# Transformer layer: three attention mixers, output projection, squared-ReLU MLP, norms

A Trainium2 kernel in Tile, and a series of changes to it. Each change is traced through the code, then its result is given.

Phase one projects the normalised input with `gemm_block` and runs three mixers as software pipelines, storing results in the DRAM tensors `dmix`. Phase two computes the output projection and both MLP layers as Strassen products: seven products fill banks `X`, `Y` and `Z`, and in `row_group` the vector engine adds them into eight `acc` tiles; the MLP-up pass collects them in two `ot` tiles. Each factor is split into a rounded high part and a remainder (`sh`/`sl`, `whi`/`wlo`), and three matmuls combine the parts. `places` lists the pools from which `new_op` takes two operand slots, and `will_free` returns a pool to the end of that list. A PSUM tile of 512 fp32 columns is one bank; the Trainium skill's PSUM page counts eight banks per partition, and the code gives four to `pg` and four to `pz`.

## The inputs

The reference program's inputs, by name, type and shape:

~~~text
x: float32 [1, 512, 2048]
norm_mix: float32 [1, 2048]
w_in: float32 [1, 2048, 5136]
swa_sinks: float32 [1, 12]
rel_bias: float32 [32, 12]
gla_gate_w: float32 [1, 16, 384]
gla_gate_b: float32 [1, 384]
gla_norm: float32 [1, 192]
swa_out_norm: float32 [1, 768]
sb_out_norm: float32 [1, 512]
w_out: float32 [1, 2048, 2048]
norm_mlp: float32 [1, 2048]
w_mlp_in: float32 [1, 2048, 8192]
w_mlp_out: float32 [1, 8192, 2048]
norm_final: float32 [2048]
~~~

## The kernel

This version passes the check below. Parts that the changes do not touch are left out, as marked.

~~~python
import math
from contextlib import ExitStack, nullcontext
import numpy as np
import concourse.bass as bass
import concourse.tile as tile
from concourse import mybir
from concourse._compat import with_exitstack
F32 = mybir.dt.float32
F32R = mybir.dt.float32r
BF16 = mybir.dt.bfloat16
I32 = mybir.dt.int32
AF = mybir.ActivationFunctionType
ALU = mybir.AluOpType
AX = mybir.AxisListType
P = 128
SEQ = 512
NT = SEQ // P
DM = 2048
DFF = 8192
HD = 64
SWA_H = 12
SWA_KV = 4
GLA_H = 4
DK = 96
DV = 192
LR = 16
SB_H = 8
EPS = 1e-6
NEG = -1e30
O_AQ, O_AK, O_AV = 0, 768, 1024
O_BQ, O_BK, O_BV, O_BR, O_LR = 1280, 1664, 2048, 2816, 3584
O_CQ, O_CK, O_CV = 3600, 4112, 4624
# ... lines 33 to 54 left out
def trunk(ctx, tc, x, norm_mix, w_in, sinks, rel_bias, gate_w, gate_b, gla_norm,
          swa_norm, sb_norm, w_out, norm_mlp, w1, w2, norm_final, hconst, honehot, out):
    nc = tc.nc
    V, S, G, T = nc.vector, nc.scalar, nc.gpsimd, nc.tensor
    S.preload_act_table_set("natural_log_exp_and_others")
    cst = ctx.enter_context(tc.tile_pool(name="cst", bufs=1))
    wp = ctx.enter_context(tc.tile_pool(name="wp", bufs=2))
    tp4 = ctx.enter_context(tc.tile_pool(name="tp4", bufs=4))
    sm = ctx.enter_context(tc.tile_pool(name="sm", bufs=4))
    dp = ctx.enter_context(tc.tile_pool(name="dp", bufs=1, space=bass.MemoryType.DRAM))
    pg = ctx.enter_context(tc.tile_pool(name="pg", bufs=4, space=bass.MemoryType.PSUM))
    pz = ctx.enter_context(tc.tile_pool(name="pz", bufs=4, space=bass.MemoryType.PSUM))
    def bcast(src, n, parts=P):
        return src.rearrange("(o n) -> o n", o=1).broadcast_to([parts, n])
    ident = cst.tile([P, P], F32, name="ident")
    nc.sync.dma_start(ident, hconst[:, 0:P])
    mhalf = cst.tile([P, 4], F32, name="mhalf")
    V.memset(mhalf, -0.5)
    def rsqrt_mean(ss, n, width):
        v = sm.tile([P, n], F32, tag=f"v{n}", name="v")
        V.tensor_scalar(out=v, in0=ss, scalar1=1.0 / width, scalar2=EPS, op0=ALU.mult, op1=ALU.add)
        r = sm.tile([P, n], F32, tag=f"r{n}", name="r")
        G.tensor_tensor(out=r, in0=v, in1=mhalf[:, :n], op=ALU.pow)
        return r
    def split_psum(ps_ap, hi_ap, lo_ap):
        S.activation(hi_ap, ps_ap, AF.Copy)
        V.tensor_tensor(out=lo_ap, in0=ps_ap, in1=hi_ap.bitcast(F32), op=ALU.subtract)
    def weights(segs, first=True):
        parts = []
        with tc.high_priority() if first else nullcontext():
            raw = wp.tile([P, 4, 512], F32, tag="raw", name="raw", bufs=2)
# ... lines 86 to 90 left out
            for half in range(2):
                part = raw[:, 2 * half : 2 * half + 2]
                hi = wp.tile([P, 2, 512], F32R, tag="whi", name="whi", bufs=3)
                lo = wp.tile([P, 2, 512], F32R, tag="wlo", name="wlo", bufs=3)
                S.activation(hi, part, AF.Copy)
                V.tensor_tensor(out=lo, in0=part, in1=hi.bitcast(F32), op=ALU.subtract)
                parts.append((hi, lo))
        return parts
    def products(ps, stat, mov, first, last):
        (sh, sl), (mh, ml) = stat, mov
        T.matmul(ps, lhsT=sh, rhs=mh, start=first, stop=False)
        T.matmul(ps, lhsT=sh, rhs=ml, start=False, stop=False)
        T.matmul(ps, lhsT=sl, rhs=mh, start=False, stop=last)
    def gemm_block(groups, acts, orient, evac, ahead=None):
        banks = []
        ng = len(groups)
        for gi, segs in enumerate(groups):
            wt = ahead(gi) if ahead else weights(segs)
            ah, al = acts[gi]
            for j in range(4):
                if gi == 0:
                    banks.append(pg.tile([P, 512], F32, tag="acc", name="acc"))
                js = slice(j * P, (j + 1) * P)
                for k in range(4):
# ... lines 115 to 118 left out
                    if orient == "A":
                        products(banks[j], (ah[:, k, js], al[:, k, js]), (wh[:, kk], wl[:, kk]), first, last)
                    else:
                        products(banks[j], (wh[:, kk, js], wl[:, kk, js]), (ah[:, k], al[:, k]), first, last)
                if gi == ng - 1:
                    evac(j, banks[j])
    ph1 = ExitStack()
    hp = ph1.enter_context(tc.tile_pool(name="hp", bufs=4, side="right"))
    p0 = ph1.enter_context(tc.tile_pool(name="p0", bufs=1))
    ps = ph1.enter_context(tc.tile_pool(name="ps", bufs=1))
    p1 = ph1.enter_context(tc.tile_pool(name="p1", bufs=1))
    def new_h(name):
        return (hp.tile([P, 4, 512], F32R, tag="hh", name=name + "h"),
                hp.tile([P, 4, 512], F32R, tag="hl", name=name + "l"))
    def t4k(name, shape):
        return tp4.tile(list(shape), F32, tag="t", name=name)
    def sa(name, shape=(P, 512), dt=F32):
        return ps.tile(list(shape), dt, tag="sa", name=name, bufs=6)
    def sb(name, shape=(P, 384), dt=F32):
        return p0.tile(list(shape), dt, tag="sb", name=name, bufs=6)
    def own(tag, bufs, name, shape=(P, 512), dt=F32):
        pool = ps if tag in ("raw2", "qkh", "v", "bias") else p0 if tag == "bqk" else p1
        return pool.tile(list(shape), dt, tag=tag, name=name, bufs=bufs)
    def raw2(name):
        return own("raw2", 3, name)
    def qkh(name, shape=(P, 512), dt=F32):
        return own("qkh", 6, name, shape, dt)
    def stage(name):
        return own("stage", 3, name)
    def values(name):
        return own("v", 2, name, (P, NT, HD))
    def junk():
        return tp4.tile([P, 512], BF16, tag="junk", name="junk", bufs=2)
    def kgroups(cols):
        return [[w_in[g * 512 : (g + 1) * 512, a:b] for a, b in cols] for g in range(4)]
    gT = cst.tile([P, 16], F32, name="gT")
    nc.sync.dma_start(gT, norm_mix)
    hT = [new_h(f"hT{q}") for q in range(4)]
    ssq = sm.tile([P, NT, 4], F32, tag="ssq", name="ssq")
    cv_groups = kgroups([(O_CV, O_CV + 512)])
    cv_weights = {}
    for q in range(4):
        xs = []
        for t in range(NT):
            xt = [raw2] * 3 + [qkh] * 6 + [stage] * 3 + [sa] * 4
            xt = xt[4 * q + t]("xt")
            nc.sync.dma_start(xt, x[t * P : (t + 1) * P, q * 512 : (q + 1) * 512])
            xs.append(xt)
        if q < 2:
            cv_weights[q] = weights(cv_groups[q], False)
        for a in range(4):
            tp = pz.tile([P, 512], F32, tag="z", name="tp")
            for t in range(NT):
                T.transpose(out=tp[:, t * P : (t + 1) * P], in_=xs[t][:, a * P : (a + 1) * P], identity=ident)
            g = gT[:, 4 * q + a : 4 * q + a + 1]
            S.activation(hT[q][0][:, a], tp, AF.Copy, scale=g)
            V.scalar_tensor_tensor(out=hT[q][1][:, a], in0=tp, scalar=g, in1=hT[q][0][:, a].bitcast(F32),
                                   op0=ALU.mult, op1=ALU.subtract)
        for t in range(NT):
            S.activation(junk(), xs[t], AF.Square, accum_out=ssq[:, t, q : q + 1])
    ss4 = sm.tile([P, NT], F32, tag="ss4", name="ss4")
    V.reduce_sum(ss4, ssq, axis=AX.X)
    rt = cst.tile([P, NT], F32, name="rt")
    V.tensor_copy(rt, rsqrt_mean(ss4, NT, DM))
    R = p1.tile([P, SEQ], F32, name="R")
    ones = p1.tile([P, P], F32, name="ones")
    V.memset(ones, 1.0)
    def spread_rows():
        rp_ = pz.tile([P, 512], F32, tag="z", name="rps")
        for t in range(NT):
            diag = sb("diag", (P, P))
            V.tensor_scalar_mul(diag, ident, rt[:, t : t + 1])
            T.matmul(rp_[:, t * P : (t + 1) * P], lhsT=ones, rhs=diag, start=True, stop=True)
        V.tensor_copy(R, rp_)
    dmix = {k: dp.tile([SEQ, w], F32, name=f"dmix{k}") for k, w in ((1536, 512), (0, 512), (512, 256), (768, 256), (1024, 512))}
    ev = [0]
    def scale_out(dst, src, scale):
        ev[0] += 1
        if ev[0] % 2:
            S.activation(dst, src, AF.Copy, scale=scale)
        else:
            V.tensor_scalar_mul(dst, src, scale)
    def copy_out(dst, src):
        ev[0] += 1
        if ev[0] % 2:
            S.copy(dst, src)
        else:
            V.tensor_copy(dst, src)
    def ev_rows(dst):
        def f(j, ps):
            tl = stage("rows")
            scale_out(tl, ps, rt[:, j : j + 1])
            nc.sync.dma_start(dst(j), tl)
        return f
    def ev_cols(dst):
        def f(j, ps):
            tl = stage("cols")
            V.tensor_tensor(out=tl, in0=ps, in1=R, op=ALU.mult)
            nc.sync.dma_start(dst[j], tl)
        return f
    def pipeline(items, stages, between=None):
        state = [dict() for _ in items]
        for step in range(len(items) + len(stages) - 1):
            if between and step in between:
                between[step]()
            for si in range(len(stages) - 1, -1, -1):
                k = step - si
                if 0 <= k < len(items):
                    stages[si](state[k], *items[k])
    QS = HD ** -0.5
    dcv = dp.tile([SEQ, 512], F32, name="dcv")
    dcq, dck = ([dp.tile([P, SEQ], F32, name=f"{n}{j}") for j in range(4)] for n in ("dcq", "dck"))
    def cv_ahead(gi):
        return cv_weights[gi] if gi in cv_weights else weights(cv_groups[gi])
    gemm_block(cv_groups, hT, "A", ev_rows(lambda j: dcv[j * P : (j + 1) * P]), cv_ahead)
    spread_rows()
    con = p1.tile([P, 2 * P + 2], F32, name="con")
# ... lines 236 to 241 left out
    identb = p0.tile([P, P], BF16, name="identb")
    negb = p0.tile([P, P], BF16, name="negb")
    V.tensor_copy(identb, ident)
    V.tensor_copy(negb, negf)
    sinkb = ps.tile([P, SWA_H], F32, name="sinkb")
    nc.sync.dma_start(sinkb, bcast(sinks, SWA_H))
    ggla = p1.tile([P, DV], F32, name="ggla")
    nc.sync.dma_start(ggla, bcast(gla_norm, DV))
    gw2 = p1.tile([33, 384], F32, name="gw2")
# ... lines 251 to 253 left out
    rb = p1.tile([33, SWA_H], F32, name="rb")
# ... lines 255 to 258 left out
    bps = pz.tile([P, 512], F32, tag="z", name="bps")
# ... lines 260 to 262 left out
    bdram = dp.tile([SWA_H, P, 384], F32, name="bdram")
# ... lines 264 to 266 left out
    def twice(src):
        raw = raw2("raw2")
        for u in range(2):
            nc.sync.dma_start(raw[u * HD : (u + 1) * HD], src)
        return raw
    def split_q(raw):
        qh = qkh("qh", dt=F32R)
        S.activation(qh, raw, AF.Copy, scale=QS)
        hi = slice(HD, P)
        V.scalar_tensor_tensor(out=qh[hi], in0=raw[hi], scalar=QS, in1=qh[hi].bitcast(F32),
                               op0=ALU.mult, op1=ALU.subtract)
        return qh
    def split_k(raw):
        kh = qkh("kh", dt=F32R)
        kl = qkh("kl", (HD, 512), F32R)
        S.activation(kh, raw, AF.Copy)
        V.tensor_tensor(out=kl, in0=raw[:HD], in1=kh[:HD].bitcast(F32), op=ALU.subtract)
        return kh, kl
    def qk(z, qh, qs, k, ks, last=True):
        kh, kl = k
        T.matmul(z, lhsT=qh[:, qs], rhs=kh[:, ks], start=True, stop=False, skip_group_check=True)
        T.matmul(z, lhsT=qh[:HD, qs], rhs=kl[:, ks], start=False, stop=last, skip_group_check=True)
    hd, oC = {}, {}
    oc = [t4k("oc", (P, 2, 512)) for _ in range(2)]
    def sb_load(st, h, i):
        if i == 0:
            rows = slice(h % 2 * HD, h % 2 * HD + HD)
            v = values("cv")
            hd[h] = [twice(dcq[h // 2][rows]), twice(dck[h // 2][rows]), v]
            nc.sync.dma_start(v, dcv[:, h * HD : (h + 1) * HD].rearrange("(j p) d -> p j d", p=P))
    def sb_split(st, h, i):
        if i == 0:
            q, k, v = hd[h]
            hd[h] = split_q(q), split_k(k), v
    def sb_logits(st, h, i):
        n = (i + 1) * P
        m = max(n, 256)
        z = st["z"] = pz.tile([P, 512], F32, tag="z", name="z")
        qh, k, _ = hd[h]
        qk(z[:, :m], qh, slice(i * P, n), k, slice(0, m), False)
        T.matmul(z[:, i * P : n], lhsT=identb, rhs=negb, start=False, stop=True, skip_group_check=True)
        e = st["e"] = sa("e")
        S.activation(e[:, :n], z[:, :n], AF.Abs)
        S.activation(e[:, :n], e[:, :n], AF.Exp, scale=-1.0)
        S.activation(e[:, :n], e[:, :n], AF.Ln, bias=1.0)
    def sb_weights(st, h, i):
        n = (i + 1) * P
        z, e = st["z"], st["e"]
        V.scalar_tensor_tensor(out=e[:, :n], in0=z[:, :n], scalar=0.0, in1=e[:, :n], op0=ALU.max, op1=ALU.add)
        c = st["c"] = sa("c")
        rev = slice(n - 1, None, -1)
        V.tensor_tensor_scan(out=c[:, rev], data0=e[:, rev], data1=e[:, rev],
                             initial=0.0, op0=ALU.add, op1=ALU.bypass)
        V.tensor_tensor(out=c[:, :n], in0=z[:, :n], in1=c[:, :n], op=ALU.subtract)
        S.activation(c[:, :n], c[:, :n], AF.Exp)
    def sb_transpose(st, h, i):
        n = (i + 1) * P
        tp = pz.tile([P, 512], F32, tag="z", name="wtp")
        for j in range(i + 1):
            T.transpose(out=tp[:, j * P : (j + 1) * P], in_=st["c"][:, j * P : (j + 1) * P], identity=ident)
        wT = st["wT"] = sa("wT")
        copy_out(wT[:, :n], tp[:, :n])
    def sb_values(st, h, i):
        u = h % 2
        if i == 0 and u == 0:
            oC[h // 2] = pz.tile([P, 512], F32, tag="z", name="oC")
        o = oC[h // 2]
        c = i * P + u * HD
        for j in range(i + 1):
            T.matmul(o[:, c : c + HD], lhsT=st["wT"][:, j * P : (j + 1) * P], rhs=hd[h][2][:, j],
                     start=(i == 0 and u == 0 and j == 0), stop=(i == NT - 1 and u == 1 and j == i),
                     skip_group_check=True)
        if u == 1 and i == NT - 1:
            for a in range(2):
# ... lines 341 to 346 left out
    ss = sm.tile([P, NT], F32, tag="ss4", name="ss4")
# ... lines 348 to 354 left out
    dsil = [dp.tile([P, 768], F32, name=f"dsil{t}") for t in range(NT)]
    dav = dp.tile([SEQ, 256], F32, name="dav")
    def silu_rows(j, ps, c0):
        n = ps.shape[1]
        b, e = own("bqk", 3, "br", (P, 384))[:, :n], own("bv", 3, "sil", (P, 384))[:, :n]
        V.tensor_scalar_mul(b, ps, rt[:, j : j + 1])
        S.activation(e, b, AF.Abs)
        S.activation(e, e, AF.Exp, scale=-1.0)
        S.activation(e, e, AF.Ln, bias=1.0)
        V.scalar_tensor_tensor(out=e, in0=b, scalar=0.0, in1=e, op0=ALU.min, op1=ALU.subtract)
        S.activation(e, e, AF.Exp)
        V.tensor_tensor(out=e, in0=b, in1=e, op=ALU.mult)
        nc.sync.dma_start(dsil[j][:, c0 : c0 + n], e)
    def ev_avr(j, ps):
        a = own("avst", 1, "av", (P, 256))
        S.activation(a, ps[:, :256], AF.Copy, scale=rt[:, j : j + 1])
        nc.sync.dma_start(dav[j * P : (j + 1) * P], a)
        silu_rows(j, ps[:, 256:], 0)
    gemm_block(kgroups([(O_AV, O_AV + 256), (O_BR, O_BR + 256)]), hT, "A", ev_avr)
    def ev_br(j, ps):
        for u in range(2):
            silu_rows(j, ps[:, u * 256 : (u + 1) * 256], 256 + u * 256)
    gemm_block(kgroups([(O_BR + 256, O_BR + 768)]), hT, "A", ev_br)
    lraw = sa("lraw", (P, 16, LR))
# ... lines 379 to 381 left out
    V.tensor_tensor(out=lsp[:, :, LR:], in0=lraw, in1=lsp[:, :, 0:LR].bitcast(F32), op=ALU.subtract)
    lps = pz.tile([P, 512], F32, tag="z", name="lps")
    for k in range(16):
        ah, al = hT[k // 4]
        T.matmul(lps[: 2 * LR], lhsT=lsp[:, k], rhs=ah[:, k % 4], start=(k == 0), stop=False)
        T.matmul(lps[: 2 * LR], lhsT=lsp[:, k], rhs=al[:, k % 4], start=False, stop=(k == 15))
    blr = p0.tile([33, 512], F32, tag="blr", name="blr")
    V.memset(blr[32:33], 1.0)
    V.tensor_tensor(out=blr[0:32], in0=lps[0:32], in1=R[0:32], op=ALU.mult)
    dbc = [[dp.tile([P, 512], F32, name=f"dbc{i}{t}") for t in range(NT)] for i in range(3)]
    def b_block(i):
        gemm_block(kgroups([(O_BQ + i * 512, O_BQ + (i + 1) * 512)]), hT, "A", ev_rows(lambda j: dbc[i][j]))
    b_block(0)
    b_block(1)
    def b_rows(tag, name, t, c0):
        tl = own(tag, 3, name, (P, 384))
        a = 0
        while a < 384:
            i, c = divmod(c0 + a, 512)
            n = min(384 - a, 512 - c)
            nc.sync.dma_start(tl[:, a : a + n], dbc[i][t][:, c : c + n])
            a += n
        return tl
    trim = tri.bitcast(I32).rearrange("p (o q) -> p o q", o=1).broadcast_to([P, 4, P])
    gst = [None]
    def gl_load(st, t):
        st["bq"], st["bk"] = b_rows("bqk", "bq", t, 0), b_rows("bqk", "bk", t, 384)
    def gl_gates(st, t):
        ts = slice(t * P, (t + 1) * P)
        zp = pz.tile([P, 512], F32, tag="z", name="gate")
        T.matmul(zp[:, :384], lhsT=blr[:, ts], rhs=gw2, start=True, stop=True)
        g = sb("g")
        S.activation(g, zp[:, :384], AF.Abs)
        S.activation(g, g, AF.Exp, scale=-1.0)
        S.activation(g, g, AF.Ln, bias=1.0)
        V.scalar_tensor_tensor(out=g, in0=zp[:, :384], scalar=0.0, in1=g, op0=ALU.min, op1=ALU.subtract)
        V.tensor_scalar(out=g, in0=g, scalar1=1.0 / 16.0, scalar2=-1.0, op0=ALU.mult, op1=ALU.max)
        bp = pz.tile([P, 512], F32, tag="z", name="bcum")
        T.matmul(bp[:, :384], lhsT=tri, rhs=g, start=True, stop=True)
        qd, ki, ke = st["qd"], st["ki"], st["ke"] = sb("qd"), sb("ki"), sb("ke")
        S.activation(qd, bp[:, :384], AF.Exp)
# ... lines 423 to 425 left out
        lp = pz.tile([P, 512], F32, tag="z", name="blater")
        T.matmul(lp[:, :384], lhsT=later, rhs=g, start=True, stop=True)
        for h in range(GLA_H):
            T.matmul(lp[:DK, 384 + 2 * h : 386 + 2 * h], lhsT=g[:, h * DK : (h + 1) * DK], rhs=ind, start=True, stop=True)
        S.activation(ke, lp[:, :384], AF.Exp)
        dec = st["dec"] = sm.tile([P, 8], F32, tag="dec", name="dec")
        S.activation(dec[:DK], lp[:DK, 384:392], AF.Exp)
        G.tensor_tensor(out=ke, in0=st["bk"], in1=ke, op=ALU.mult)
    def gl_scores(st, t):
        if t:
            load_v(st, t)
        for nm in ("qd", "ki"):
            tp = pz.tile([P, 512], F32, tag="z", name="gtp")
# ... lines 439 to 442 left out
        sp = pz.tile([P, 512], F32, tag="z", name="sp")
# ... lines 444 to 449 left out
    def load_v(st, t):
        st["bv"] = b_rows("bv", "bva", t, 768), b_rows("bv", "bvb", t, 1152)
    def gl_values(st, t):
# ... lines 453 to 456 left out
        for c in range(2):
# ... lines 458 to 462 left out
            new = tp4.tile([DK, 768], F32, tag="t1", name="st", bufs=2)
            for pr, vt in enumerate(st["bv"]):
                dsp = pz.tile([P, 512], F32, tag="z", name="dsp")
# ... lines 466 to 479 left out
        ssb = sm.tile([P, GLA_H], F32, tag="ssb", name="ssb")
        ob = []
        for pr, vt in enumerate(st["bv"]):
            o = pz.tile([P, 512], F32, tag="z", name="oB")
# ... lines 484 to 503 left out
    def gl_out(st, t):
        ts = slice(t * P, (t + 1) * P)
        for h in range(GLA_H):
            a = st["ob"][h // 2][:, h % 2 * DV : h % 2 * DV + DV]
            V.scalar_tensor_tensor(out=a, in0=a, scalar=st["r"][:, h : h + 1], in1=ggla, op0=ALU.mult, op1=ALU.mult)
        for pr in range(2):
            a = st["ob"][pr]
            G.tensor_tensor(out=a, in0=a, in1=st["sil"][:, pr * 384 : (pr + 1) * 384], op=ALU.mult)
        nc.sync.dma_start(dmix[768][ts], st["ob"][0][:, :256])
        nc.sync.dma_start(dmix[1024][ts, :128], st["ob"][0][:, 256:])
        nc.sync.dma_start(dmix[1024][ts, 128:], st["ob"][1])
    pipeline([(t,) for t in range(NT)], [gl_load, gl_gates, gl_scores, gl_values, gl_out],
             {3: lambda: b_block(2)})
    daqk = [[dp.tile([P, SEQ], F32, name=f"daqk{half}{j}") for j in range(4)] for half in range(2)]
    def aqk_block(half):
        gemm_block(kgroups([(O_AQ + 384 * half, O_AQ + 384 * half + 384), (O_AK + 128 * half, O_AK + 128 * half + 128)]),
                   hT, "W", ev_cols(daqk[half]))
# ... lines 521 to 523 left out
    def sw_load(st, h, ip):
# ... lines 525 to 528 left out
        if h % 3 == 0:
            v = values("av")
            kv[g] = [twice(blk[3][g % 2 * HD : (g % 2 + 1) * HD]), v]
            nc.sync.dma_start(v, dav[:, g * HD : (g + 1) * HD].rearrange("(j p) d -> p j d", p=P))
        bias = own("bias", 2, "bias", (P, 256))
        bsrc = bdram[h]
        nc.sync.dma_start(bias, bass.AP(bsrc.tensor, bsrc.offset + P - 1, [[383, P], [1, 256]]))
        qb[h] = [twice(blk[h % 6 // 2][h % 2 * HD : (h % 2 + 1) * HD]), bias]
    def sw_split(st, h, ip):
        if ip:
            return
        g = h // 3
        if h % 3 == 0:
            kv[g][0] = split_k(kv[g][0])
        qb[h][0] = split_q(qb[h][0])
    def sw_logits(st, h, ip):
        if h % 2 == 0 and ip == 0:
            sw[h // 2] = [sm.tile([P, NT, 2], F32, tag=n, name=n, bufs=3) for n in ("mx", "nm", "den")]
        mx, nm, den = sw[h // 2]
        qh, bias = qb[h]
        z = pz.tile([P, 512], F32, tag="z", name="z")
        L = st["L"] = sa("L")
# ... lines 551 to 554 left out
        for u in range(2):
            i = 2 * ip + u
            n = 256 if i else P
            us = slice(u * 256, u * 256 + n)
            V.tensor_tensor_reduce(out=L[:, us], in0=z[:, us], in1=bias[:, 256 - n :], scale=1.0,
                                   scalar=sinkb[:, h : h + 1], op0=ALU.add, op1=ALU.max,
                                   accum_out=mx[:, i, h % 2 : h % 2 + 1])
        ii = slice(2 * ip, 2 * ip + 2)
        V.tensor_scalar_mul(nm[:, ii, h % 2], mx[:, ii, h % 2], -1.0)
    def sw_probs(st, h, ip):
        mx, nm, den = sw[h // 2]
        hu = slice(h % 2, h % 2 + 1)
        for u in range(2):
            i = 2 * ip + u
            us = slice(u * 256, u * 256 + (256 if i else P))
            S.activation(st["L"][:, us], st["L"][:, us], AF.Exp, bias=nm[:, i, hu], accum_out=den[:, i, hu])
    def sw_transpose(st, h, ip):
        tp = pz.tile([P, 512], F32, tag="z", name="ptp")
        pT = st["pT"] = sa("pT")
        for u in range(2):
            for j in range(2 if ip + u else 1):
                s = u * 256 + j * P
                T.transpose(out=tp[:, s : s + P], in_=st["L"][:, s : s + P], identity=ident)
        if ip:
            copy_out(pT, tp)
        else:
            copy_out(pT[:, :P], tp[:, :P])
            copy_out(pT[:, 256:], tp[:, 256:])
    def sw_values(st, h, ip):
        hu, hq = h % 2, h // 2
        if hu == 0 and ip == 0:
            oA[hq] = pz.tile([P, 512], F32, tag="z", name="oA")
        o = oA[hq]
        v = kv[h // 3][1]
        for u in range(2):
            i = 2 * ip + u
            c = i * P + hu * HD
            for j in range(2 if i else 1):
                s = u * 256 + j * P
                T.matmul(o[:, c : c + HD], lhsT=st["pT"][:, s : s + P], rhs=v[:, max(i - 1, 0) + j],
                         start=(hu == 0 and i == 0 and j == 0), stop=(hu == 1 and i == NT - 1 and j == 1),
                         skip_group_check=True)
        if hu == 0 or ip == 0:
            return
        mx, nm, den = sw[hq]
        es = sm.tile([P, NT, 2], F32, tag="es", name="es")
# ... lines 601 to 609 left out
    pipeline([(h, ip) for h in range(SWA_H) for ip in range(2)],
             [sw_load, sw_split, sw_logits, sw_probs, sw_transpose, sw_values],
             {12: lambda: aqk_block(1)})
    gswa = [sa("gswa", (P, 384)) for _ in range(2)]
    for c in range(2):
        nc.sync.dma_start(gswa[c], bcast(swa_norm[c * 384 : (c + 1) * 384], 384))
    ss = sm.tile([P, NT, 2], F32, tag="ss8", name="ss8")
# ... lines 617 to 619 left out
    ssr = sm.tile([P, NT], F32, tag="ss4", name="ss4")
# ... lines 621 to 624 left out
            o = oa[i][:, c * 384 : (c + 1) * 384]
            V.scalar_tensor_tensor(out=o, in0=o, scalar=r[:, i : i + 1], in1=gswa[c], op0=ALU.mult, op1=ALU.mult)
        nc.sync.dma_start(dmix[0][i * P : (i + 1) * P], oa[i][:, :512])
        nc.sync.dma_start(dmix[512][i * P : (i + 1) * P], oa[i][:, 512:])
    ph1.close()
    s1 = ctx.enter_context(tc.tile_pool(name="s1", bufs=16, side="right", reuse_waits="tile"))
    s3 = ctx.enter_context(tc.tile_pool(name="s3", bufs=5, side="right", reuse_waits="tile"))
    s2 = ctx.enter_context(tc.tile_pool(name="s2", bufs=9, side="right", reuse_waits="tile"))
    rp = ctx.enter_context(tc.tile_pool(name="rp", bufs=2, reuse_waits="tile"))
    def slot(pool, name, shape, dt=F32):
        return pool.tile(list(shape), dt, tag="s", name=name)
    nbank = [-1]
    def bank(name):
        if nbank[0] < 0:
            if name != "Y":
                return pg.tile([P, 512], F32, tag="acc", name=name)
            nbank[0] = 4
        ring = [(pg, "acc")] * 4 + [(pz, "z")] * 4
        pool, tag = ring[nbank[0] % 8]
        nbank[0] += 1
        return pool.tile([P, 512], F32, tag=tag, name=name)
    def add(out_, a, b, eng=G):
        eng.tensor_tensor(out=out_, in0=a, in1=b, op=ALU.add)
    def sub(out_, a, b, eng=G):
        eng.tensor_tensor(out=out_, in0=a, in1=b, op=ALU.subtract)
    ORDER = ("A11", "S1", "S2", "A12", "S3", "S4", "A22")
    ORDER0 = ("A11", "A12", "S1", "S2", "S4", "S3", "A22")
    def t_operands(quad, order):
        b11, b12, b21, b22 = ([quad(i, j, h) for h in range(2)] for i in (1, 2) for j in (1, 2))
        shape = [P, b11[0].shape[1], b11[0].shape[2]]
        def diff(o, a, b):
            for h in range(2):
                sub(o[h], a[h], b[h])
        t1 = []
        src = {"A11": b11, "S1": t1, "S2": b11, "A12": b21, "S3": b12, "S4": b22, "A22": b21}
        for p in order:
            with tc.high_priority():
                if p == "A11":
                    t1.extend(tp4.tile(shape, F32, tag="t1", name="t1", bufs=2) for _ in range(2))
# ... lines 664 to 670 left out
                for half in src[p]:
                    hi = wp.tile(shape, F32R, tag="whi", name="whi", bufs=3)
                    lo = wp.tile(shape, F32R, tag="wlo", name="wlo", bufs=3)
                    S.activation(hi, half, AF.Copy)
                    V.tensor_tensor(out=lo, in0=half, in1=hi.bitcast(F32), op=ALU.subtract)
                    res.append((hi, lo))
            yield p, res
    def raw_tiles(srcs):
        res = []
        with tc.high_priority():
            for i, ap in enumerate(srcs):
                raw = (wp, rp)[i // 2].tile([P, 4, 512], F32, tag="raw", name="raw", bufs=2)
                nc.sync.dma_start(raw, ap.rearrange("(k p) n -> p k n", p=P))
                res.append(raw)
        return res
    def strassen(quad, sops, mm, nb, after, order=ORDER, before=None):
        X = Y = Z = None
        for p, wt in t_operands(quad, order):
            if before:
                before(p)
            if p == "A11":
                X = dst = [bank("X") for _ in range(nb)]
            elif p == "S1":
                Z = dst = [bank("Z") for _ in range(nb)]
            elif p == "A12":
                Y = dst = [bank("Y") for _ in range(nb)]
            else:
                dst = Z if p == "S4" else X
            for h in range(2):
                mm(dst, sops[p], wt[h], h, h == 0 and p in ("A11", "S1", "A12"))
            after(p, X, Y, Z)
    def row_group(acc, sops, wsrc, k1, k2, done=None):
        for np_ in range(2):
            raws = raw_tiles([wsrc[k : k + 512, n * 1024 + np_ * 512 : n * 1024 + np_ * 512 + 512]
                              for k in (k1, k2) for n in range(2)])
            def quad(i, j, h):
                return raws[2 * (i - 1) + j - 1][:, 2 * h : 2 * h + 2]
            def mm(dst, s, wt, h, start):
                (sh, sl, _), (wh, wl) = s, wt
                for u in range(2):
                    us = slice(u * P, (u + 1) * P)
                    for k in range(2):
                        kc = 2 * h + k
                        T.matmul(dst[u], lhsT=sh[:, kc, us], rhs=wh[:, k], start=start and k == 0, stop=False, skip_group_check=True)
                        T.matmul(dst[u], lhsT=sh[:, kc, us], rhs=wl[:, k], start=False, stop=False, skip_group_check=True)
                        T.matmul(dst[u], lhsT=sl[:, kc, us], rhs=wh[:, k], start=False, stop=h == 1 and k == 1, skip_group_check=True)
            def after(p, X, Y, Z):
                todo = {"A11": (X, 0, 0), "S1": (Z, 1, 1), "S2": (X, 0, 1), "A12": (Y, 0, 0),
                        "S3": (X, 1, 1), "S4": (Z, 0, 1), "A22": (X, 1, 0)}[p]
                bk, th, nh = todo
                for u in range(2):
                    a = acc[2 * th + u][nh][:, np_ * 512 : np_ * 512 + 512]
                    V.tensor_tensor(out=a, in0=bk[u], in1=a, op=ALU.add)
                if done:
                    done(p, np_)
            strassen(quad, sops, mm, 2, after)
    places = [(s1, s1, True)] * 7 + [(s1, s2, True)] + [(s2, s2, True)] * 3
    def new_op():
        pool = places.pop(0)
        return slot(pool[0], "sh", (P, 4, 256), F32R), slot(pool[1], "sl", (P, 4, 256), F32R), pool
    def will_free(*names_ops):
        places.extend(op[2] for op in names_ops)
    def split_bank(ps, hi, lo):
        S.activation(hi, ps, AF.Copy)
        V.tensor_tensor(out=lo, in0=ps, in1=hi.bitcast(F32), op=ALU.subtract)
    def nat_transpose(nat, op, u):
        ps = bank("tp")
        for k in range(4):
            T.transpose(out=ps[:, k * P : (k + 1) * P], in_=nat[:, k * P : (k + 1) * P], identity=ident)
        us = slice(u * P, (u + 1) * P)
        split_bank(ps.rearrange("p (k q) -> p k q", q=P), op[0][:, :, us], op[1][:, :, us])
    def load_acc(src):
        rows = []
        acc_pool = {(2, 0): s2, (3, 0): s2, (1, 1): s1}
        for t in range(NT):
            rows.append([slot(acc_pool.get((t, nh), s3), "acc", (P, 1024)) for nh in range(2)])
            for nh in range(2):
                nc.sync.dma_start(rows[t][nh], src(t, nh))
        return rows
    def s_operands(a, put, spare, eng, order=ORDER):
        def each(f, o, x, y):
            for u, tiles in enumerate(zip(o, x, y)):
                f(*tiles, eng[u % len(eng)])
        t = []
        for p in order:
            if p == "S1":
                each(sub, a[1, 1], a[1, 1], a[2, 1])
                each(add, a[2, 1], a[2, 1], a[2, 2])
            elif p == "S2":
                t.extend(spare())
                each(sub, t, a[2, 2], a[1, 1])
            elif p == "S4":
                each(sub, a[1, 2], a[1, 2], t)
            put(p, {"A11": a[1, 1], "S1": a[2, 1], "S2": t, "A12": a[1, 2], "S3": a[1, 1],
                    "S4": a[1, 2], "A22": a[2, 2]}[p])
            yield p
    QUADS = ((1, 1), (2, 1), (2, 2), (1, 2))
    def mixed_operands(k1, k2, tile_=lambda n: tp4.tile([P, 2, 512], F32, tag="t", name=n)):
        a, sops = {}, {}
        for i, j in QUADS:
            n = tile_("nat")
            k0, c0 = (k1, k2)[j - 1], 0
            while c0 < 512:
                src = dmix[k0 + c0]
                w = src.shape[1]
                nc.sync.dma_start(n[:, :, c0 : c0 + w], src[(i - 1) * 256 : i * 256].rearrange("(u p) c -> p u c", p=P))
                c0 += w
            a[i, j] = [n]
        def put(name, tiles):
            op = sops[name] = new_op()
            for u in range(2):
                nat_transpose(tiles[0][:, u], op, u)
        list(s_operands(a, put, lambda: [tile_("nat")], (V,)))
        will_free(*(sops[p] for p in ORDER))
        return sops
    with tc.high_priority():
        sops = mixed_operands(1536, 1024, lambda n: slot(s3, n, (P, 2, 512)))
    acc = load_acc(lambda t, nh: x[t * P : (t + 1) * P, nh * 1024 : (nh + 1) * 1024])
    row_group(acc, sops, w_out, 1536, 1024)
    sops = mixed_operands(0, 512)
    dx2 = [[dp.tile([P, 1024], F32, name=f"dx2{t}{nh}") for nh in range(2)] for t in range(NT)]
    gml = []
    for nh in range(2):
        g = tp4.tile([P, 1024], F32, tag="t", name="gml")
        nc.sync.dma_start(g, bcast(norm_mlp[nh * 1024 : (nh + 1) * 1024], 1024))
        gml.append(g)
    up_ops = {}
    xsq = [sm.tile([P, 4], F32, tag="ssq4", name="xsq") for _ in range(NT)]
    quad = {(th + 1, nh + 1): [acc[2 * th + u][nh] for u in range(2)] for th in range(2) for nh in range(2)}
    places.extend([(s2, s2, False), (s3, s1, False), (s3, s3, False)])
    def put2(name, tiles):
        ops = up_ops[name] = [new_op(), new_op()]
        for u in range(2):
            for h in range(2):
                nat_transpose(tiles[u][:, h * 512 : (h + 1) * 512], ops[h], u)
    def norm_rows(th):
        for u in range(2):
            t = 2 * th + u
            ss = sm.tile([P, 1], F32, tag="ss", name="ss")
            V.reduce_sum(ss, xsq[t], axis=AX.X)
            r = rsqrt_mean(ss, 1, DM)
            for nh in range(2):
                q = quad[th + 1, nh + 1]
                dst = q[u]
                if (th, nh) == (1, 0):
                    dst = tp4.tile([P, 1024], F32, tag="t", name="hn")
                V.scalar_tensor_tensor(out=dst, in0=q[u], scalar=r, in1=gml[nh], op0=ALU.mult, op1=ALU.mult)
                q[u] = dst
    FINAL = {"A12": (0, 0), "S3": (1, 1), "S4": (0, 1), "A22": (1, 0)}
    def squares(sq, p, np_):
        if p in FINAL:
            th, nh = FINAL[p]
            for u in range(2):
                t = 2 * th + u
                junk = tp4.tile([P, 512], BF16, tag="junk", name="junk", bufs=2)
                S.activation(junk, acc[t][nh][:, np_ * 512 : np_ * 512 + 512], AF.Square,
                             accum_out=sq[t][:, 2 * np_ + nh : 2 * np_ + nh + 1])
    def x2_done(p, np_):
        squares(xsq, p, np_)
        if p in FINAL:
            th, nh = FINAL[p]
            for u in range(2):
                t = 2 * th + u
                cs = slice(np_ * 512, np_ * 512 + 512)
                nc.sync.dma_start(dx2[t][nh][:, cs], acc[t][nh][:, cs])
        if np_ == 1 and p == "S4":
            norm_rows(0)
    row_group(acc, sops, w_out, 0, 512, x2_done)
    up_gen = s_operands(quad, put2, lambda: [acc[2 + u][0] for u in range(2)], (V, G), ORDER0)
    def up_operand(p):
        assert next(up_gen) == p
        if p == "A12":
            norm_rows(1)
    NG = DFF // 1024
    da = [dp.tile([1024, SEQ], F32, name=f"da{g}") for g in range(NG)]
    for b in range(DFF // 512):
        raws = raw_tiles([w1[k * 512 : (k + 1) * 512, b * 512 : (b + 1) * 512] for k in range(4)])
        def wquad(i, j, h):
            return raws[2 * (i - 1) + h][:, :, (j - 1) * 256 : j * 256]
        def mm(dst, s, wt, h, start):
            (sh, sl, _), (wh, wl) = s[h], wt
            for j in range(2):
                js = slice(j * P, (j + 1) * P)
                o = dst[0][:, j * 256 : (j + 1) * 256]
                for k in range(4):
                    T.matmul(o, lhsT=wh[:, k, js], rhs=sh[:, k], start=start and j == 0 and k == 0, stop=False, skip_group_check=True)
                    T.matmul(o, lhsT=wh[:, k, js], rhs=sl[:, k], start=False, stop=False, skip_group_check=True)
                    T.matmul(o, lhsT=wl[:, k, js], rhs=sh[:, k], start=False, stop=h == 1 and k == 3, skip_group_check=True)
        ot = [tp4.tile([P, 2, 512], F32, tag="t", name="ot") for _ in range(2)]
        def view(th, nh):
            return ot[nh][:, :, th * 256 : (th + 1) * 256]
        def finish(th, nh):
            v = view(th, nh)
            G.tensor_tensor(out=v, in0=v, in1=v, op=ALU.mult)
        def after(p, X, Y, Z):
            bk = {"S1": Z, "S4": Z, "A12": Y}.get(p, X)[0].rearrange("p (j q) -> p j q", j=2)
            th, nh, first = {"A11": (0, 0, 1), "S1": (1, 1, 1), "S2": (0, 1, 1), "A12": (0, 0, 0),
                             "S3": (1, 1, 0), "S4": (0, 1, 0), "A22": (1, 0, 1)}[p]
# ... lines 869 to 871 left out
            elif first:
                S.copy(v, bk)
            else:
                V.tensor_tensor(out=v, in0=bk, in1=v, op=ALU.add)
                S.activation(v, v, AF.Relu)
            if not first or p == "A22":
                finish(th, nh)
        strassen(wquad, up_ops, mm, 1, after, *((ORDER0, up_operand) if b == 0 else ()))
        for nh in range(2):
            r0 = b % 2 * 512 + nh * 256
            nc.sync.dma_start(da[b // 2][r0 : r0 + 256].rearrange("(j p) q -> p j q", p=P), ot[nh])
    fsq = [sm.tile([P, 4], F32, tag="ssq4", name="fsq") for _ in range(NT)]
    gfin = []
    def finish_rows(t):
        ss = sm.tile([P, 1], F32, tag="ss", name="ss")
        V.reduce_sum(ss, fsq[t], axis=AX.X)
        r = rsqrt_mean(ss, 1, DM)
        for nh in range(2):
            V.scalar_tensor_tensor(out=acc[t][nh], in0=acc[t][nh], scalar=r, in1=gfin[nh], op0=ALU.mult, op1=ALU.mult)
            nc.sync.dma_start(out[t * P : (t + 1) * P, nh * 1024 : (nh + 1) * 1024], acc[t][nh])
    def y_done(p, np_):
        squares(fsq, p, np_)
        if np_ == 1 and p in ("S4", "A22"):
            th = 0 if p == "S4" else 1
            for u in range(2):
                finish_rows(2 * th + u)
    will_free(*(op for p in ORDER for op in up_ops[p]))
    places = [pool for pool in places if pool[2]]
    def down_operands(g):
        a, sops = {}, {}
        for i, j in QUADS:
            if g == 0 and j == 2:
                v = slot(s2, "av", (P, 4, 256))
            else:
                v = tp4.tile([P, 4, 256], F32, tag="t", name="av")
            k0 = (j - 1) * 512
            nc.sync.dma_start(v, da[g][k0 : k0 + 512, (i - 1) * 256 : i * 256].rearrange("(k p) q -> p k q", p=P))
            a[i, j] = [v]
        def put(name, tiles):
            op = sops[name] = new_op()
            S.activation(op[0], tiles[0], AF.Copy)
            V.tensor_tensor(out=op[1], in0=tiles[0], in1=op[0].bitcast(F32), op=ALU.subtract)
        list(s_operands(a, put, lambda: [tp4.tile([P, 4, 256], F32, tag="t", name="av")], (G,)))
        will_free(*(sops[p] for p in ORDER))
        return sops
    for g in range(NG):
        sops = down_operands(g)
        if g == 0:
            acc = load_acc(lambda t, nh: dx2[t][nh])
        if g == NG - 1:
            pool = places.pop(0)
            for nh in range(2):
                gt = slot(pool[nh], "gfin", (P, 1024))
                nc.sync.dma_start(gt, bcast(norm_final[nh * 1024 : (nh + 1) * 1024], 1024))
                gfin.append(gt)
        row_group(acc, sops, w2, g * 1024, g * 1024 + 512, y_done if g == NG - 1 else None)
_INS = ['x', 'norm_mix', 'w_in', 'swa_sinks', 'rel_bias', 'gla_gate_w', 'gla_gate_b', 'gla_norm',
        'swa_out_norm', 'sb_out_norm', 'w_out', 'norm_mlp', 'w_mlp_in', 'w_mlp_out', 'norm_final']
def kernel(**inputs):
    import concourse.bacc as _bacc
    from concourse.bass_utils import run_bass_kernel_spmd as _run
    nc = _bacc.Bacc("TRN2", target_bir_lowering=False, num_devices=1)
    arrays, args = {}, []
    def add(name, a):
        arrays[name] = a
        args.append(nc.dram_tensor(name, a.shape, mybir.dt.from_np(a.dtype), kind="ExternalInput").ap())
    for name in _INS:
        a = np.ascontiguousarray(inputs[name])
        if name not in ("rel_bias", "norm_final"):
            a = a[0]
        if name == "norm_mix":
# ... lines 943 to 947 left out
    args.append(nc.dram_tensor("out", (SEQ, DM), F32, kind="ExternalOutput").ap())
    with tile.TileContext(nc, schedule_with_timeline_sim=True) as tc:
        trunk(tc, *args)
    r = _run(nc, [arrays], core_ids=[0])
    return np.asarray(r.results[0]["out"]).reshape(1, SEQ, DM)
~~~

## The check

Each version is built for the chip and then run in the instruction-level simulator with its race detector on. The run must end, and the outputs must be finite and agree with the reference within bounds. A version can fail by a data race (a PSUM bank conflict among them), a semaphore race, a deadlock, NaN or inf, wrong values, a read of memory that it has not written, or a refusal by the build. The simulator fills memory that was never written with NaN and refuses most reads of bytes that still belong to an earlier tile. Tile gives a tile its slot at its first write; tiles of one tag take their slots in the order in which the code first writes them, while other ready work may be reordered; a deadlock over slots is found when the kernel is built.

## Change 1, to the kernel above

~~~diff
--- before.py
+++ after.py
@@ -137,7 +137,7 @@
     def sb(name, shape=(P, 384), dt=F32):
         return p0.tile(list(shape), dt, tag="sb", name=name, bufs=6)
     def own(tag, bufs, name, shape=(P, 512), dt=F32):
-        pool = ps if tag in ("raw2", "qkh", "v", "bias") else p0 if tag == "bqk" else p1
+        pool = ps if tag in ("raw2", "qkh", "v", "bias") else p0 if tag in ("bqk", "bv", "ob") else p1
         return pool.tile(list(shape), dt, tag=tag, name=name, bufs=bufs)
     def raw2(name):
         return own("raw2", 3, name)
@@ -385,7 +385,7 @@
         ah, al = hT[k // 4]
         T.matmul(lps[: 2 * LR], lhsT=lsp[:, k], rhs=ah[:, k % 4], start=(k == 0), stop=False)
         T.matmul(lps[: 2 * LR], lhsT=lsp[:, k], rhs=al[:, k % 4], start=False, stop=(k == 15))
-    blr = p0.tile([33, 512], F32, tag="blr", name="blr")
+    blr = p1.tile([33, 512], F32, tag="blr", name="blr")
     V.memset(blr[32:33], 1.0)
     V.tensor_tensor(out=blr[0:32], in0=lps[0:32], in1=R[0:32], op=ALU.mult)
     dbc = [[dp.tile([P, 512], F32, name=f"dbc{i}{t}") for t in range(NT)] for i in range(3)]
@@ -569,7 +569,8 @@
             us = slice(u * 256, u * 256 + (256 if i else P))
             S.activation(st["L"][:, us], st["L"][:, us], AF.Exp, bias=nm[:, i, hu], accum_out=den[:, i, hu])
     def sw_transpose(st, h, ip):
-        tp = pz.tile([P, 512], F32, tag="z", name="ptp")
+        pool, tag = (pz, "z") if h < 7 else (pg, "acc")
+        tp = pool.tile([P, 512], F32, tag=tag, name="ptp")
         pT = st["pT"] = sa("pT")
         for u in range(2):
             for j in range(2 if ip + u else 1):
@@ -628,17 +629,13 @@
         nc.sync.dma_start(dmix[512][i * P : (i + 1) * P], oa[i][:, 512:])
     ph1.close()
     s1 = ctx.enter_context(tc.tile_pool(name="s1", bufs=16, side="right", reuse_waits="tile"))
-    s3 = ctx.enter_context(tc.tile_pool(name="s3", bufs=5, side="right", reuse_waits="tile"))
-    s2 = ctx.enter_context(tc.tile_pool(name="s2", bufs=9, side="right", reuse_waits="tile"))
+    s3 = ctx.enter_context(tc.tile_pool(name="s3", bufs=6, side="right", reuse_waits="tile"))
+    s2 = ctx.enter_context(tc.tile_pool(name="s2", bufs=8, side="right", reuse_waits="tile"))
     rp = ctx.enter_context(tc.tile_pool(name="rp", bufs=2, reuse_waits="tile"))
     def slot(pool, name, shape, dt=F32):
         return pool.tile(list(shape), dt, tag="s", name=name)
-    nbank = [-1]
+    nbank = [0]
     def bank(name):
-        if nbank[0] < 0:
-            if name != "Y":
-                return pg.tile([P, 512], F32, tag="acc", name=name)
-            nbank[0] = 4
         ring = [(pg, "acc")] * 4 + [(pz, "z")] * 4
         pool, tag = ring[nbank[0] % 8]
         nbank[0] += 1
@@ -724,10 +721,10 @@
                 if done:
                     done(p, np_)
             strassen(quad, sops, mm, 2, after)
-    places = [(s1, s1, True)] * 7 + [(s1, s2, True)] + [(s2, s2, True)] * 3
+    places = [s1] * 8 + [s3] * 3
     def new_op():
         pool = places.pop(0)
-        return slot(pool[0], "sh", (P, 4, 256), F32R), slot(pool[1], "sl", (P, 4, 256), F32R), pool
+        return slot(pool, "sh", (P, 4, 256), F32R), slot(pool, "sl", (P, 4, 256), F32R), pool
     def will_free(*names_ops):
         places.extend(op[2] for op in names_ops)
     def split_bank(ps, hi, lo):
@@ -741,9 +738,8 @@
         split_bank(ps.rearrange("p (k q) -> p k q", q=P), op[0][:, :, us], op[1][:, :, us])
     def load_acc(src):
         rows = []
-        acc_pool = {(2, 0): s2, (3, 0): s2, (1, 1): s1}
         for t in range(NT):
-            rows.append([slot(acc_pool.get((t, nh), s3), "acc", (P, 1024)) for nh in range(2)])
+            rows.append([slot(s2, "acc", (P, 1024)) for _ in range(2)])
             for nh in range(2):
                 nc.sync.dma_start(rows[t][nh], src(t, nh))
         return rows
@@ -783,8 +779,7 @@
         list(s_operands(a, put, lambda: [tile_("nat")], (V,)))
         will_free(*(sops[p] for p in ORDER))
         return sops
-    with tc.high_priority():
-        sops = mixed_operands(1536, 1024, lambda n: slot(s3, n, (P, 2, 512)))
+    sops = mixed_operands(1536, 1024, lambda n: slot(s3, n, (P, 2, 512)))
     acc = load_acc(lambda t, nh: x[t * P : (t + 1) * P, nh * 1024 : (nh + 1) * 1024])
     row_group(acc, sops, w_out, 1536, 1024)
     sops = mixed_operands(0, 512)
@@ -797,7 +792,7 @@
     up_ops = {}
     xsq = [sm.tile([P, 4], F32, tag="ssq4", name="xsq") for _ in range(NT)]
     quad = {(th + 1, nh + 1): [acc[2 * th + u][nh] for u in range(2)] for th in range(2) for nh in range(2)}
-    places.extend([(s2, s2, False), (s3, s1, False), (s3, s3, False)])
+    places.extend([s2] * 3)
     def put2(name, tiles):
         ops = up_ops[name] = [new_op(), new_op()]
         for u in range(2):
@@ -896,7 +891,7 @@
             for u in range(2):
                 finish_rows(2 * th + u)
     will_free(*(op for p in ORDER for op in up_ops[p]))
-    places = [pool for pool in places if pool[2]]
+    del places[11:]
     def down_operands(g):
         a, sops = {}, {}
         for i, j in QUADS:
@@ -921,7 +916,7 @@
         if g == NG - 1:
             pool = places.pop(0)
             for nh in range(2):
-                gt = slot(pool[nh], "gfin", (P, 1024))
+                gt = slot(pool, "gfin", (P, 1024))
                 nc.sync.dma_start(gt, bcast(norm_final[nh * 1024 : (nh + 1) * 1024], 1024))
                 gfin.append(gt)
         row_group(acc, sops, w2, g * 1024, g * 1024 + 512, y_done if g == NG - 1 else None)
~~~

The change moves all `acc` tiles to an eight-slot `s2`, gives operands single-pool `places` over `s1`, a six-slot `s3` and `s2`, trims with `del places[11:]`, and re-homes some phase-one tiles and banks. Two things are to be checked: whether every place that `del places[11:]` keeps can get two slots while `acc` is live, and whether the `acc` and `z` banks turn over with `nbank` starting at 0.

Fourteen pools are popped for `up_ops` in `ORDER0`: five `s1`, three `s3`, three `s1`, three `s2`. `will_free` returns them in `ORDER`, as three `s1`, three `s3`, three `s1`, `s2`, `s1`, `s1`, `s2`, `s2`. So `del places[11:]` keeps the `s2` at index 9. Group 0 pops indices 0 to 6, and `load_acc` fills the eight `s2` slots with eight `acc` tiles. Group 1 pops `s1`, `s1`, `s2`: its `S2` operand asks two slots of a full pool.

No `acc` tile leaves before `finish_rows` in group 7. That needs group 1's `S2` product, which adds into the second halves of rows 0 and 1, summed by `fsq`, and whose `X` goes on into rows 2 and 3 through `S3` and `A22`. The product reads `sh`, and `sh` waits for `acc`: the circle is closed.

The banks turn over. `row_group` holds six of eight at once, and in the MLP-up pass only `X`, `Y` and `Z` outlast a `tp`, which `split_bank` reads and releases. The build stops on `s2`.

Verdict: it deadlocks.

Result: the version deadlocked.

~~~text
DeadlockException: Deadlock detected!
Tile sh_14261 (needed by I-14263, InstActivation from kernel.py::907) is waiting for a slot of tag 's' of pool 's2' (bufs=8); all of that tag's slots are held by acc_13701, acc_13702, acc_13705, acc_13706, acc_13709, acc_13710, acc_13713, acc_13714.
Tile raw_14548 (needed by I-14549, InstDMACopy from kernel.py::680) is waiting for a slot of tag 'raw' (without tag= or offset=, a tile's tag is its name) of pool 'rp' (bufs=2); all of that tag's slots are held by raw_14286, raw_14288.
Tile av_14824 (needed by I-14825, InstTensorTensor from kernel.py::646) is waiting for a slot of tag 't' of pool 'tp4' (bufs=4); all of that tag's slots are held by av_14259, av_14806, av_14810, av_14812.
[cut]
~~~

## Change 2, to the kernel above

~~~diff
--- before.py
+++ after.py
@@ -137,7 +137,7 @@
     def sb(name, shape=(P, 384), dt=F32):
         return p0.tile(list(shape), dt, tag="sb", name=name, bufs=6)
     def own(tag, bufs, name, shape=(P, 512), dt=F32):
-        pool = ps if tag in ("raw2", "qkh", "v", "bias") else p0 if tag == "bqk" else p1
+        pool = ps if tag in ("raw2", "qkh", "v", "bias") else p0 if tag in ("bqk", "bv", "ob") else p1
         return pool.tile(list(shape), dt, tag=tag, name=name, bufs=bufs)
     def raw2(name):
         return own("raw2", 3, name)
@@ -385,7 +385,7 @@
         ah, al = hT[k // 4]
         T.matmul(lps[: 2 * LR], lhsT=lsp[:, k], rhs=ah[:, k % 4], start=(k == 0), stop=False)
         T.matmul(lps[: 2 * LR], lhsT=lsp[:, k], rhs=al[:, k % 4], start=False, stop=(k == 15))
-    blr = p0.tile([33, 512], F32, tag="blr", name="blr")
+    blr = p1.tile([33, 512], F32, tag="blr", name="blr")
     V.memset(blr[32:33], 1.0)
     V.tensor_tensor(out=blr[0:32], in0=lps[0:32], in1=R[0:32], op=ALU.mult)
     dbc = [[dp.tile([P, 512], F32, name=f"dbc{i}{t}") for t in range(NT)] for i in range(3)]
@@ -569,7 +569,8 @@
             us = slice(u * 256, u * 256 + (256 if i else P))
             S.activation(st["L"][:, us], st["L"][:, us], AF.Exp, bias=nm[:, i, hu], accum_out=den[:, i, hu])
     def sw_transpose(st, h, ip):
-        tp = pz.tile([P, 512], F32, tag="z", name="ptp")
+        pool, tag = (pz, "z") if h < 7 else (pg, "acc")
+        tp = pool.tile([P, 512], F32, tag=tag, name="ptp")
         pT = st["pT"] = sa("pT")
         for u in range(2):
             for j in range(2 if ip + u else 1):
@@ -628,17 +629,12 @@
         nc.sync.dma_start(dmix[512][i * P : (i + 1) * P], oa[i][:, 512:])
     ph1.close()
     s1 = ctx.enter_context(tc.tile_pool(name="s1", bufs=16, side="right", reuse_waits="tile"))
-    s3 = ctx.enter_context(tc.tile_pool(name="s3", bufs=5, side="right", reuse_waits="tile"))
-    s2 = ctx.enter_context(tc.tile_pool(name="s2", bufs=9, side="right", reuse_waits="tile"))
+    s2 = ctx.enter_context(tc.tile_pool(name="s2", bufs=14, side="right", reuse_waits="tile"))
     rp = ctx.enter_context(tc.tile_pool(name="rp", bufs=2, reuse_waits="tile"))
     def slot(pool, name, shape, dt=F32):
         return pool.tile(list(shape), dt, tag="s", name=name)
-    nbank = [-1]
+    nbank = [0]
     def bank(name):
-        if nbank[0] < 0:
-            if name != "Y":
-                return pg.tile([P, 512], F32, tag="acc", name=name)
-            nbank[0] = 4
         ring = [(pg, "acc")] * 4 + [(pz, "z")] * 4
         pool, tag = ring[nbank[0] % 8]
         nbank[0] += 1
@@ -724,10 +720,10 @@
                 if done:
                     done(p, np_)
             strassen(quad, sops, mm, 2, after)
-    places = [(s1, s1, True)] * 7 + [(s1, s2, True)] + [(s2, s2, True)] * 3
+    places = [s1] * 8 + [s2] * 3
     def new_op():
         pool = places.pop(0)
-        return slot(pool[0], "sh", (P, 4, 256), F32R), slot(pool[1], "sl", (P, 4, 256), F32R), pool
+        return slot(pool, "sh", (P, 4, 256), F32R), slot(pool, "sl", (P, 4, 256), F32R), pool
     def will_free(*names_ops):
         places.extend(op[2] for op in names_ops)
     def split_bank(ps, hi, lo):
@@ -741,9 +737,8 @@
         split_bank(ps.rearrange("p (k q) -> p k q", q=P), op[0][:, :, us], op[1][:, :, us])
     def load_acc(src):
         rows = []
-        acc_pool = {(2, 0): s2, (3, 0): s2, (1, 1): s1}
         for t in range(NT):
-            rows.append([slot(acc_pool.get((t, nh), s3), "acc", (P, 1024)) for nh in range(2)])
+            rows.append([slot(s2, "acc", (P, 1024)) for _ in range(2)])
             for nh in range(2):
                 nc.sync.dma_start(rows[t][nh], src(t, nh))
         return rows
@@ -783,8 +778,7 @@
         list(s_operands(a, put, lambda: [tile_("nat")], (V,)))
         will_free(*(sops[p] for p in ORDER))
         return sops
-    with tc.high_priority():
-        sops = mixed_operands(1536, 1024, lambda n: slot(s3, n, (P, 2, 512)))
+    sops = mixed_operands(1536, 1024, lambda n: slot(s2, n, (P, 2, 512)))
     acc = load_acc(lambda t, nh: x[t * P : (t + 1) * P, nh * 1024 : (nh + 1) * 1024])
     row_group(acc, sops, w_out, 1536, 1024)
     sops = mixed_operands(0, 512)
@@ -797,7 +791,7 @@
     up_ops = {}
     xsq = [sm.tile([P, 4], F32, tag="ssq4", name="xsq") for _ in range(NT)]
     quad = {(th + 1, nh + 1): [acc[2 * th + u][nh] for u in range(2)] for th in range(2) for nh in range(2)}
-    places.extend([(s2, s2, False), (s3, s1, False), (s3, s3, False)])
+    places.extend([s2] * 3)
     def put2(name, tiles):
         ops = up_ops[name] = [new_op(), new_op()]
         for u in range(2):
@@ -896,7 +890,7 @@
             for u in range(2):
                 finish_rows(2 * th + u)
     will_free(*(op for p in ORDER for op in up_ops[p]))
-    places = [pool for pool in places if pool[2]]
+    del places[11:]
     def down_operands(g):
         a, sops = {}, {}
         for i, j in QUADS:
@@ -919,9 +913,8 @@
         if g == 0:
             acc = load_acc(lambda t, nh: dx2[t][nh])
         if g == NG - 1:
-            pool = places.pop(0)
             for nh in range(2):
-                gt = slot(pool[nh], "gfin", (P, 1024))
+                gt = slot(s2, "gfin", (P, 1024))
                 nc.sync.dma_start(gt, bcast(norm_final[nh * 1024 : (nh + 1) * 1024], 1024))
                 gfin.append(gt)
         row_group(acc, sops, w2, g * 1024, g * 1024 + 512, y_done if g == NG - 1 else None)
~~~

The change merges `s3` into a fourteen-slot `s2` holding `acc`, first `nat` tiles, `gfin` and some operands, and re-homes some phase-one tiles and PSUM banks. Two things are to be checked: whether the operands placed in `s2` after `del places[11:]` always find slots beside eight `acc` tiles, and whether both `gfin` tiles get `s2` slots before `finish_rows` needs them.

`del places[11:]` keeps seven `s1` and four `s2` places. With seven pops a group, groups 0 to 7 take 3, 1, 4, 3, 1, 3, 3 and 2 `s2` places. Eight `acc` tiles leave six of fourteen slots, which is three places. Group 0's two `av` tiles and six operand tiles come before `acc` in the tag and need nothing from it. Earlier, the MLP-up pass puts twelve operand tiles in `s2`: `S1` and `S2` fill the six slots beside the first `acc` tiles once the projection's operands are read, `S4` ends four `acc` tiles, and `S3` takes two of those slots and ends two more tiles, which gives `A22` its four.

Group 2 asks eight slots: `A11`, `S1` and `S2` take six, and `A22` waits. The weight halves for `A22` hold two of three `whi` slots, but the third still turns over. The second `np_` pass converts `A11` half 0, multiplies it, then does the same with half 1. Its `X` takes two banks, and the first pass holds six of eight. Those matmuls are the last readers of the `A11` operand, so its two slots go to `A22`.

In group 7, `A11` and `S3` take four slots. Then 8 + 4 + 2 is fourteen, and both `gfin` tiles wait only for group 6's operands, which do not wait for `finish_rows`.

Verdict: it passes the check.

Result: the version passed the check.

## Change 3, on top of change 2

~~~diff
--- before.py
+++ after.py
@@ -629,7 +629,8 @@
         nc.sync.dma_start(dmix[512][i * P : (i + 1) * P], oa[i][:, 512:])
     ph1.close()
     s1 = ctx.enter_context(tc.tile_pool(name="s1", bufs=16, side="right", reuse_waits="tile"))
-    s2 = ctx.enter_context(tc.tile_pool(name="s2", bufs=14, side="right", reuse_waits="tile"))
+    s3 = ctx.enter_context(tc.tile_pool(name="s3", bufs=6, side="right", reuse_waits="tile"))
+    s2 = ctx.enter_context(tc.tile_pool(name="s2", bufs=8, side="right", reuse_waits="tile"))
     rp = ctx.enter_context(tc.tile_pool(name="rp", bufs=2, reuse_waits="tile"))
     def slot(pool, name, shape, dt=F32):
         return pool.tile(list(shape), dt, tag="s", name=name)
@@ -720,7 +721,7 @@
                 if done:
                     done(p, np_)
             strassen(quad, sops, mm, 2, after)
-    places = [s1] * 8 + [s2] * 3
+    places = [s1] * 8 + [s3] * 3
     def new_op():
         pool = places.pop(0)
         return slot(pool, "sh", (P, 4, 256), F32R), slot(pool, "sl", (P, 4, 256), F32R), pool
@@ -778,7 +779,7 @@
         list(s_operands(a, put, lambda: [tile_("nat")], (V,)))
         will_free(*(sops[p] for p in ORDER))
         return sops
-    sops = mixed_operands(1536, 1024, lambda n: slot(s2, n, (P, 2, 512)))
+    sops = mixed_operands(1536, 1024, lambda n: slot(s3, n, (P, 2, 512)))
     acc = load_acc(lambda t, nh: x[t * P : (t + 1) * P, nh * 1024 : (nh + 1) * 1024])
     row_group(acc, sops, w_out, 1536, 1024)
     sops = mixed_operands(0, 512)
@@ -890,7 +891,7 @@
             for u in range(2):
                 finish_rows(2 * th + u)
     will_free(*(op for p in ORDER for op in up_ops[p]))
-    del places[11:]
+    places = [pool for pool in places if pool is not s2]
     def down_operands(g):
         a, sops = {}, {}
         for i, j in QUADS:
@@ -913,8 +914,9 @@
         if g == 0:
             acc = load_acc(lambda t, nh: dx2[t][nh])
         if g == NG - 1:
+            pool = places.pop(0)
             for nh in range(2):
-                gt = slot(s2, "gfin", (P, 1024))
+                gt = slot(pool, "gfin", (P, 1024))
                 nc.sync.dma_start(gt, bcast(norm_final[nh * 1024 : (nh + 1) * 1024], 1024))
                 gfin.append(gt)
         row_group(acc, sops, w2, g * 1024, g * 1024 + 512, y_done if g == NG - 1 else None)
~~~

The change splits `s2` into a six-slot `s3` for operands and first `nat` tiles and an eight-slot `s2`, filters `s2` out of `places`, and takes `gfin` from a popped place. Two things are to be checked: whether the up operands placed in `s2` get slots from `acc` tiles already finished with, and whether the filtered `places` matches the slots `down_operands` and `gfin` can obtain.

Before the MLP-up pass `places` holds five `s1`, three `s3`, three `s1` and three `s2`. In `ORDER0` the three `s2` places fall to the second operand of `S3` and both of `A22`: six tiles, in a pool whose eight slots hold `acc`. `norm_rows(1)` moves quadrant (2, 1) into `hn` tiles, so `t` occupies `acc[2][0]` and `acc[3][0]`. The `S2` and `S4` steps finish with `t`, and `S4` finishes with `acc[0][1]` and `acc[1][1]`. Four slots are thus free for `S3`, which takes two. Its transposes end `acc[0][0]` and `acc[1][0]`, and `A22` gets its four.

The filter leaves eight `s1` and three `s3` places: sixteen and six slots, exactly the pool sizes. `s2` then serves group 0's two `av` tiles, which end with that group's operands, and eight `acc` tiles. Group 7 starts at index 49 mod 11 = 5 and uses one `s3` and six `s1` places. The place popped for `gfin` is an `s1`, last used by group 6's `A12`, so fourteen of sixteen `s1` slots suffice.

Verdict: it passes the check.

Result: the version passed the check.

## Change 4, on top of change 2

~~~diff
--- before.py
+++ after.py
@@ -569,8 +569,7 @@
             us = slice(u * 256, u * 256 + (256 if i else P))
             S.activation(st["L"][:, us], st["L"][:, us], AF.Exp, bias=nm[:, i, hu], accum_out=den[:, i, hu])
     def sw_transpose(st, h, ip):
-        pool, tag = (pz, "z") if h < 7 else (pg, "acc")
-        tp = pool.tile([P, 512], F32, tag=tag, name="ptp")
+        tp = pz.tile([P, 512], F32, tag="z", name="ptp")
         pT = st["pT"] = sa("pT")
         for u in range(2):
             for j in range(2 if ip + u else 1):
~~~

The change allocates every `ptp` tile of `sw_transpose` from `pz` under tag `z`, instead of using `pg` under tag `acc` from head 7 on. Two things are to be checked: whether the four `z` slots turn over among the logits, `ptp` and `oA` tiles for all heads, and whether the ring in `bank`, starting at `nbank` 0, gets its first `z` slots once phase one releases them.

Twelve heads with two `ip` values make 24 items, each writing one logits `z` and one `ptp`; each of six head pairs writes one `oA`. `V.tensor_tensor_reduce` reads `z` into `L`, and `copy_out` reads `ptp` into `pT`, after which each bank is free. `L` lives over three steps and `pT` over two, so five of the six `sa` slots serve them. An `oA` collects four items. Four `ptp` and four logits tiles stand between it and the next `oA`; they pass through the other three slots, and none needs `oA` in order to be read. The next `oA` is written after the fourth item's `sw_values`, so no pair needs its successor's slot.

`bank` gives its first four calls to `acc`, whose last phase-one user is `aqk_block(1)` at step 12. The fifth call is the first `z`. Every phase-one `z` tile stands before it in the tag and waits for nothing in phase two, so the slots come free. `split_bank` then empties each `tp` into operands that use fourteen of sixteen `s1` slots.

Verdict: it passes the check.

Result: the version passed the check.

## Change 5, on top of change 3

~~~diff
--- before.py
+++ after.py
@@ -738,8 +738,9 @@
         split_bank(ps.rearrange("p (k q) -> p k q", q=P), op[0][:, :, us], op[1][:, :, us])
     def load_acc(src):
         rows = []
+        acc_pool = {(2, 0): s2, (3, 0): s2, (1, 1): s1}
         for t in range(NT):
-            rows.append([slot(s2, "acc", (P, 1024)) for _ in range(2)])
+            rows.append([slot(acc_pool.get((t, nh), s3), "acc", (P, 1024)) for nh in range(2)])
             for nh in range(2):
                 nc.sync.dma_start(rows[t][nh], src(t, nh))
         return rows
~~~

The change spreads the eight `acc` tiles of `load_acc` over three pools, five in `s3`, two in `s2` and one in `s1`, leaving pool sizes and `places` unchanged. Two things are to be checked: whether the six `s3` slots serve five live `acc` tiles and the operands that `places` puts there, and whether the sixteen `s1` slots serve `acc[1][1]` beside the `s1` operands.

`acc_pool.get((t, nh), s3)` sends (0, 0), (0, 1), (1, 0), (2, 1) and (3, 1) to `s3`. The five `nat` tiles there have been read by then, so one of six slots stays free. After the first `mixed_operands`, `places` begins `s1`, `s3`, `s3`, `s3`, and the second call puts `S1`, `S2` and `A12` in `s3`: six tiles. The `sh` of `S1` takes the sixth slot, and its `sl` finds none.

That `sh` stays, because `V.tensor_tensor(out=lo, in0=ps, in1=hi.bitcast(F32), op=ALU.subtract)` must read it while first writing `sl`. The five `acc` tiles stay for the second `row_group`: `S1` adds into (2, 1) and (3, 1), `S2` into (0, 1), `A12` into (0, 0) and (1, 0). Those operands stand at or behind `sl` in the tag, so no slot returns and the circle is closed.

`s1` suffices here: fourteen operand tiles and `acc[1][1]` fill fifteen of sixteen slots, and later operands follow as `row_group` reads the first. The MLP-down loop asks the same of `s3`, but lies behind this stop.

Verdict: it deadlocks.

Result: the version deadlocked.

~~~text
DeadlockException: Deadlock detected!
Tile raw_6200 (needed by I-6201, InstDMACopy from kernel.py::680) is waiting for a slot of tag 'raw' (without tag= or offset=, a tile's tag is its name) of pool 'wp' (bufs=2); all of that tag's slots are held by raw_5914, raw_5916.
Tile raw_6204 (needed by I-6205, InstDMACopy from kernel.py::680) is waiting for a slot of tag 'raw' (without tag= or offset=, a tile's tag is its name) of pool 'rp' (bufs=2); all of that tag's slots are held by raw_5918, raw_5920.
Tile sl_5800 (needed by I-5807, InstTensorTensor from kernel.py::732) is waiting for a slot of tag 's' of pool 's3' (bufs=6); all of that tag's slots are held by acc_5231, acc_5232, acc_5235, acc_5240, acc_5244, sh_5799.
[cut]
~~~
